# A change to a kernel

A Trainium2 kernel in raw Bass. Each change is traced through the code before it is run; then its result is given, and at the end why.

## The inputs

From the reference program:

~~~python
D_MODEL = 1024
BATCH = 1
SEQ = 256
DEPTH = 2
HEAD_DIM = 64
N_HEADS = 16
D_MIX = N_HEADS * HEAD_DIM
N_HEADS_A = 8
N_KV_A = 2
WINDOW = 128
N_HEADS_B = 4
MOBA_BLOCK = 256
MOBA_TOPK = 3
N_HEADS_C = 4
C_KV_LATENT = 128
N_IDX_HEADS = 4
IDX_DIM = 64
DSA_TOPK = 256
D_FF = 2816
N_BUCKETS = 32
MAX_DISTANCE = 128
RMS_EPS = 1e-6
Q_BLOCK = 128
A_Q = N_HEADS_A * HEAD_DIM
A_KV = N_KV_A * HEAD_DIM
B_QKV = N_HEADS_B * HEAD_DIM
C_Q = N_HEADS_C * HEAD_DIM
C_QIDX = N_IDX_HEADS * IDX_DIM
COL_SIZES = (A_Q, A_KV, A_KV, B_QKV, B_QKV, B_QKV, C_Q, C_KV_LATENT, C_QIDX, IDX_DIM, N_IDX_HEADS)
D_IN = A_Q + 2 * A_KV + 3 * B_QKV + C_Q + C_KV_LATENT + C_QIDX + IDX_DIM + N_IDX_HEADS
N_MIXERS = 2
N_CONV_LAYERS = (DEPTH + 1) // 2
N_ATTN_LAYERS = DEPTH // 2
CONV_WIDTH = 31
HEAD_DIM_2 = D_MODEL // N_HEADS
D_ATTN = N_HEADS * HEAD_DIM_2
BLOCK_Q = 128
LN_EPS = 1e-5
_first_inputs = second_inputs
_narrow_inputs = second_inputs
ATTN_WIDTH = N_HEADS * HEAD_DIM
def setup_inputs(seed=0):
    out = dict(first_inputs(seed))
    for name, value in second_inputs(seed + 1).items():
        if name != "x":
            out[name + "_2"] = value
    for name, value in third_inputs(seed + 2).items():
        if name != "x":
            out[name + "_3"] = value
    return out
def setup_inputs(seed=0):
    import zlib
    import numpy as np
    out = dict(_drawn_inputs(seed))
    spreads = {}
    factors = {'l0_attn_norm_3': 8.0,
     'l0_w_in_3': 3.757,
     'l0_cmp_pe_k_3': 8.0,
     'l0_cmp_w1_k_3': 8.0,
     'l0_cmp_w2_k_3': 8.0,
     'l0_cmp_pe_v_3': 64.0,
     'l0_cmp_w1_v_3': 8.0,
     'l0_cmp_w2_v_3': 7.749,
     'l0_w_out_3': 3.55,
     'l0_ffn_norm_3': 8.0,
     'l0_peer_wq_3': 8.0,
     'l0_peer_keys_3': 8.0,
     'l0_peer_u_3': 8.0,
     'l0_peer_v_3': 8.0,
     'l1_attn_norm_3': 8.0,
     'l1_w_in_3': 3.092,
     'l1_f_bias_3': 64.0,
     'l1_w_out_3': 3.064,
     'l1_ffn_norm_3': 22.883,
     'l1_peer_wq_3': 8.0,
     'l1_peer_keys_3': 8.0,
     'l1_peer_u_3': 8.0,
     'l1_peer_v_3': 8.0,
     'final_norm_3': 7.846}
    for name, (base, spread) in spreads.items():
        noise = np.random.default_rng([zlib.crc32(name.encode()), seed]).standard_normal(out[name].shape)
        drawn = base * np.exp(spread * noise) if base else spread * noise
        out[name] = __import__('jax').numpy.asarray(drawn.astype(out[name].dtype))
    for name, factor in factors.items():
        out[name] = (out[name] * factor).astype(out[name].dtype)
    return out
~~~

## The kernel

This version passes the check below. Parts that the changes do not touch are left out, as marked.

~~~python
import itertools
import math
from contextlib import ExitStack
import numpy as np
import concourse.bass as bass
from concourse import mybir
F32 = mybir.dt.float32
F32R = mybir.dt.float32r
U32 = mybir.dt.uint32
BF16 = mybir.dt.bfloat16
ALU = mybir.AluOpType
ACT = mybir.ActivationFunctionType
AX_X = mybir.AxisListType.X
P = 128
T = 256
TT = T // P
D = 1024
DC = D // P
# ... lines 19 to 21 left out
FF = 2816
FC = FF // P
# ... lines 24 to 34 left out
PH = 8
# ... lines 36 to 38 left out
HALF = ROUNDS // 2
# ... lines 40 to 61 left out
    half = np.float32(HD // 2)
# ... lines 63 to 89 left out
CONST_W = _at
VECTORS = [(f"ffn1_norm{l}", 8) for l in range(2)] + [(f"mix_norm{l}", 8) for l in range(2)] \
    + [(f"ffn2_norm{l}", 8) for l in range(2)] + [("final_norm", 8)] + [(f"kv_norm{l}", 1) for l in range(2)] \
    + [(f"g2_{l}_{n}", 8) for l in range(2) for n in range(3)] + [("final_g2", 8)] \
# ... lines 94 to 105 left out
HIDDEN_W = FC * 2 * T
class Signal:
    def __init__(self, ctx, nc, name, step=1):
        self.sem = ctx.enter_context(nc.semaphore(name))
        self.step, self.count, self.start = step, 0, 0
    def up(self):
        self.count += self.step
# ... lines 113 to 118 stand in the diff
    def __init__(self, nc, dram, out, ctx, plan):
        self.nc, self.dram, self.out, self.plan = nc, dram, out, plan
        self.signals = []
        at = -(-nc.sbuf_base // 64) * 64
        end = nc.sbuf_usable_end // 64 * 64
        def sbuf(name, width, dt=F32, alias=None):
            nonlocal at
            place = at if alias is None else alias
            if alias is None:
# ... lines 128 to 130 left out
        def signal(name, step=1):
            self.signals.append(Signal(ctx, nc, name, step))
            return self.signals[-1]
        psum = ctx.enter_context(nc.psum_tensor("psum", [P, 8 * BANK], F32))
        self.banks = [psum[:, i * BANK:(i + 1) * BANK] for i in range(8)]
        self.bank_pairs = [psum[:, 2 * i * BANK:2 * (i + 1) * BANK].rearrange("p (e k) -> p e k", e=2) for i in range(4)]
        places = [at + 4 * SLAB * i for i in range(RING)]
        self.slabs = [sbuf(f"slab{i}", SLAB) for i in range(RING)]
        self.low = [sbuf(f"slab_low{i}", SLAB, F32R, place) for i, place in enumerate(places)]
        self.high = [sbuf(f"slab_high{i}", SLAB, F32R) for i in range(PARTS)]
        self.x = sbuf("x", DC * T).rearrange("p (c t) -> p c t", t=T)
        self.h = sbuf("h_parts", DC * 2 * T, F32R).rearrange("p (c a t) -> p c a t", a=2, t=T)
        self.consts = sbuf("consts", CONST_W)
# ... lines 144 to 151 left out
        self.rounded, self.slab_done = signal("slab_rounded"), signal("slab_done")
        self.rest = signal("slab_rest")
        self.x_done = signal("x_done")
        self.squared, self.squares_added = signal("squared"), signal("squares_added")
        self.summed, self.meaned, self.rooted = signal("squares_summed"), signal("mean_ready"), signal("root_ready")
        self.scaled, self.h_rounded, self.h_ready = signal("scaled"), signal("h_rounded"), signal("h_ready")
        self.evacuated = signal("evacuated")
        self.dve_step, self.act_step, self.pool_step, self.pe_step = (signal(f"{e}_step") for e in ("dve", "act", "pool", "pe"))
        self.up_scaled, self.gated, self.multiplied = signal("up_scaled"), signal("gated"), signal("multiplied")
        self.up_copied, self.up_added, self.pair_done = signal("up_copied"), signal("up_added"), signal("pair_done")
# ... lines 162 to 198 left out
        self.first_pair = 0 if before in ("ffn", None) else 1
        self.sum_bank = self.banks[1 if before == "ffn" and stage != "ffn" else 7]
    def x_ready(self, j):
        if self.x_done.start == 0:
            return self.small, 32
        return self.x_done, self.x_done.start - 3 + j
    def const(self, name):
        at, width, rows = CONST_AT[name]
        return self.consts[0:rows, at:at + width]
    def vec(self, name, k=0, n=1):
        at = VEC_AT[name][0]
        return self.vectors[:, at + k:at + k + n]
# ... lines 211 to 242 left out
    v.seconds, v.both, v.acts = k.carve(2, 2, T), k.carve(2, 2, T), k.carve(2, T)
# ... lines 244 to 263 left out
        for pair in range(NP):
# ... lines 265 to 276 left out
    v.jobs = [(v.qi[:, 0:2, :], 0), (v.qi[:, 2:4, :], 0)] + [(v.q[:, 2 * j:2 * j + 2, :], 0) for j in range(4)] \
# ... lines 278 to 306 left out
    v.jobs = [(v.q[:, 2 * j:2 * j + 2, :], 0) for j in range(4)] + [(v.keys[:, 2 * j:2 * j + 2, :], 0) for j in range(4)] \
# ... lines 308 to 331 left out
    v.jobs = [(dst[:, 2 * j:2 * j + 2, :], 0) if dst is not v.v else (v.v[:, :, j * T:(j + 1) * T], T) for j in range(4) for dst in (v.q, v.keys, v.v)]
# ... lines 333 to 352 left out
    v.jobs = [("rope", v.kc, 0), ("into", v.vc, 0)]
# ... lines 354 to 396 left out
    v.firsts = k.carve(2, BATCH, P)
# ... lines 398 to 400 left out
    v.chosen, v.q, v.at = k.carve(TT, 3, NSEL), k.carve(2, T), k.carve(2, TT, TOPK, dt=U32)
    v.best, v.found, v.index = k.carve(2, 4, TOPK), k.carve(2, 4, TOPK, dt=U32), k.carve(2, 4, TOPK)
    v.part, v.ranks, v.small = k.carve(4, TOPK, dt=U32), k.carve(4, TOPK), k.carve(TT, 3, PH)
    v.tops = [v.chosen[:, i, 2, :].rearrange("p (h j) -> p h j", h=PH) for i in range(TT)]
    v.seq = peer_order()
# ... lines 406 to 422 left out
class TensorE:
    def __init__(self, k):
        self.k, self.slab = k, 0
    def take(self):
        k = self.k
        n = self.slab
        self.slab += 1
        k.nc.tensor.wait_ge(k.rest.sem, n + 1)
        return k.high[n % PARTS], k.low[n % RING]
    def product(self, out, lhs, rhs, first, last, **options):
        nc = self.k.nc
        nc.tensor.matmul(out, lhs[0], rhs[0], start=first, stop=False, **options)
        nc.tensor.matmul(out, lhs[0], rhs[1], start=False, stop=False, **options)
        return nc.tensor.matmul(out, lhs[1], rhs[0], start=False, stop=last, **options)
    def stage_enters(self, consts):
        k = self.k
        ready, value = k.x_ready(0)
        k.nc.tensor.wait_ge(ready.sem, value)
        if consts:
            k.nc.tensor.wait_ge(k.move.sem, 16)
    def x_read(self, j):
        ready, value = self.k.x_ready(j)
        self.k.nc.tensor.wait_ge(ready.sem, value)
    def norm(self, v):
        k, nc = self.k, self.k.nc
        bank = k.sum_bank
# ... lines 449 to 457 left out
    def project_slab(self, n, bank, by_token=0):
        k, nc = self.k, self.k.nc
        high, low = self.take()
        width = by_token or T
        w = [part[:, 0:DC * width].rearrange("p (k n) -> p k n", k=DC) for part in (high, low)]
        for half in range(2):
            for c in range(DC):
                if n == 0 and half == 0:
                    nc.tensor.wait_ge(k.h_ready.sem, k.h_ready.at(c + 1))
                h = k.h[:, c, 0, :], k.h[:, c, 1, :]
                cols = slice(half * P, (half + 1) * P)
                if by_token:
                    mm = self.product(bank[:, half * T:half * T + width], [part[:, cols] for part in h],
                                      [part[:, c, :] for part in w], c == 0, c == DC - 1)
                else:
                    mm = self.product(bank[:, half * T:(half + 1) * T], [part[:, c, cols] for part in w], h, c == 0, c == DC - 1)
        mm.then_inc(k.slab_done.up())
    def out_project(self, first_chunk):
        k, nc = self.k, self.k.nc
        for j in range(DC // 2):
            if j >= 2:
                nc.tensor.wait_ge(k.x_done.sem, k.x_done.at(j - 1))
            high, low = self.take()
            w = [part.rearrange("p (k n) -> p k n", k=DC) for part in (high, low)]
            bank = k.banks[j % 2]
            for half in range(2):
                for c in range(DC):
                    if j == 0 and half == 0:
                        nc.tensor.wait_ge(k.h_ready.sem, k.h_ready.at(first_chunk + c + 1))
                    cols = slice(half * P, (half + 1) * P)
                    mm = self.product(bank[:, half * T:(half + 1) * T], [part[:, c, cols] for part in w],
                                      (k.h[:, c, 0, :], k.h[:, c, 1, :]), c == 0, c == DC - 1)
            mm.then_inc(k.slab_done.up())
    def product_wide(self, out, lhs, rhs, first, last, **options):
        nc = self.k.nc
        nc.tensor.matmul(out, lhs[0], rhs, start=first, stop=False, **options)
        return nc.tensor.matmul(out[:, 0, :], lhs[1], rhs[:, 0, :], start=False, stop=last, **options)
    def ffn(self, v, first):
# ... lines 496 to 519 stand in the diff
                nc.tensor.matmul(k.banks[7][:, 0:T], k.const("ones"), v.squares[:, 0, :], start=True, stop=False)
                nc.tensor.matmul(k.banks[7][:, 0:T], k.const("ones"), v.squares[:, 1, :], start=False, stop=True).then_inc(k.summed.up())
            if f == 1 and first:
                nc.tensor.wait_ge(k.meaned.sem, k.meaned.at(1))
                self.bias_lines()
        for r in range(FC // 2):
            high, low = self.take()
            for e in range(2):
                f = 2 * r + e
                nc.tensor.wait_ge(k.hidden_ready.sem, k.hidden_ready.at(f + 1))
                for n in range(DC):
                    c = (n + 4 + 2 * k.first_pair) % DC if f == 0 else n
                    if f == 0 and n % 2 == 0:
                        nc.tensor.wait_ge(k.up_added.sem, k.up_added.at(FC - 3 + n // 2))
                    cols = slice(e * D + c * P, e * D + (c + 1) * P)
                    mm = self.product_wide(k.banks[c].rearrange("p (a t) -> p a t", a=2), (high[:, cols], low[:, cols]), k.hidden[:, f],
                                           f == 0, f == FC - 1)
                    if f == FC - 1 and c in (1, 3, 5):
                        mm.then_inc(k.pair_done.up())
            mm.then_inc(k.slab_done.up())
# ... lines 540 to 597 left out
        for n, (_, by_token) in enumerate(v.jobs):
# ... lines 599 to 633 left out
    def conv(self, v):
# ... lines 635 to 643 left out
        for m in range(CONV_ON_PE * TAPS):
            c, tap = DC - CONV_ON_PE + m // TAPS, m % TAPS
            bank = k.banks[4 + c % 2]
# ... lines 647 to 671 left out
        for n, (_, by_token) in enumerate(v.jobs):
# ... lines 673 to 675 left out
    def stick(self, v):
# ... lines 677 to 681 left out
        for part in range(2):
            for n in range(NP):
                hd = part * NP + n
                rows = slice(HD * (hd % 2), HD * (hd % 2) + HD)
                bank = k.banks[n % 2]
# ... lines 687 to 689 left out
                nc.tensor.matmul(bank[:, T:STICK_W], v.keys[rows, hd // 2, P:T], v.q[rows, hd // 2, P:T],
                                 start=True, stop=True).then_inc(k.scored.up())
            for n in range(NP):
                bank = k.banks[2 + n % 2]
                nc.tensor.wait_ge(k.masked.sem, k.masked.at(part * NP + n + 1))
                if n >= 2:
                    nc.tensor.wait_ge(k.summed_up.sem, k.summed_up.at(part * NP + n - 1))
                nc.tensor.matmul(bank[:, 0:T], k.const("later"), v.z[:, n, 0:T], start=True, stop=False, skip_group_check=True)
                nc.tensor.matmul(bank[:, P:T], k.const("ones"), v.z[:, n, T:STICK_W], start=False, stop=True, skip_group_check=True)
                nc.tensor.matmul(bank[:, T:STICK_W], k.const("later"), v.z[:, n, T:STICK_W], start=True, stop=True,
                                 skip_group_check=True).then_inc(k.suffixed.up())
            for pair in range(NP // 2):
                bank = k.banks[4 + pair % 2]
                at = part * NP // 2 + pair
                nc.tensor.wait_ge(k.powered.sem, k.powered.at(part * NP + 2 * pair + 2))
                if at >= 2:
                    nc.tensor.wait_ge(k.collected_act.sem, k.collected_act.at(at - 1))
                for e in range(2):
                    n = 2 * pair + e
                    hd = part * NP + n
                    rows = slice(HD * e, HD * e + HD)
                    nc.tensor.matmul(bank[rows, 0:T], v.v[:, 0, hd * HD:(hd + 1) * HD], v.beta[:, n, 0:T], start=True, stop=False,
                                     skip_group_check=True)
                    mm = nc.tensor.matmul(bank[rows, P:T], v.v[:, 1, hd * HD:(hd + 1) * HD], v.beta[:, n, T:STICK_W], start=False, stop=True,
                                          skip_group_check=True)
                mm.then_inc(k.valued.up())
            nc.tensor.wait_ge(k.collected_act.sem, k.collected_act.at((part + 1) * NP // 2))
        self.out_project(DC)
    def project_half(self, n, half, bank, by_token=0):
        k, nc = self.k, self.k.nc
        if half == 0:
# ... lines 721 to 730 stand in the diff
                                  [part[:, c, :] for part in w], c == 0, c == DC - 1)
            else:
                mm = self.product(bank[:, half * T:(half + 1) * T], [part[:, c, cols] for part in w], h, c == 0, c == DC - 1)
        if half == 1:
            mm.then_inc(k.slab_done.up())
    def mixed_half(self, v, j, e):
        k, nc = self.k, self.k.nc
        if e == 0:
            self.pair = self.take()
        high, low = self.pair
        nc.tensor.wait_ge(k.mixed_ready.sem, k.mixed_ready.at(2 * j + e + 1))
        mixed = v.mixed[:, 2 * j + e, 0, :], v.mixed[:, 2 * j + e, 1, :]
        for c in range(DC):
            cols = slice(e * D + c * P, e * D + (c + 1) * P)
            mm = self.product(k.banks[c // 2][:, (c % 2) * T:(c % 2 + 1) * T], (high[:, cols], low[:, cols]), mixed,
                              j == 0 and e == 0 and c % 2 == 0, j == DC // 2 - 1 and e == 1, skip_group_check=True)
        if e == 1:
            mm.then_inc(k.slab_done.up())
# ... lines 749 to 801 left out
            nc.tensor.wait_ge(k.evacuated.sem, k.evacuated.at(2 * (it["pair"] // 2) + 2))
# ... lines 803 to 836 left out
    def nsa(self, v):
# ... lines 838 to 841 left out
        for n, (kind, _, by_token) in enumerate(v.jobs):
# ... lines 843 to 861 left out
        for a in range(2):
            for g in range(2):
                for half in range(2):
                    high, low = self.take()
# ... lines 866 to 873 left out
                    mm.then_inc(k.slab_done.up())
# ... lines 875 to 950 left out
    def key_scores(self, v, hd):
        k, nc = self.k, self.k.nc
        bank = k.banks[6 + hd % 2]
# ... lines 954 to 963 left out
    def expert_up(self, r, e):
# ... lines 965 to 969 left out
        high, low = self.pair
# ... lines 971 to 974 left out
        if e == 1:
            mm.then_inc(k.slab_done.up())
    def expert_down(self, r, e):
# ... lines 978 to 981 left out
        high, low = self.pair
        at = FIRST_HIDDEN + 2 * (r % 2) + e
# ... lines 984 to 988 left out
        if e == 1:
            mm.then_inc(k.slab_done.up())
    def cross(self, v, b):
        k, nc = self.k, self.k.nc
        bank = k.banks[6 + b % 2]
# ... lines 994 to 999 left out
class ScalarE:
    def __init__(self, k):
        self.k, self.slab = k, 0
    def round_slab(self):
# ... lines 1004 to 1010 left out
        if m >= PARTS:
            nc.scalar.wait_ge(k.slab_done.sem, m - PARTS + 1)
        nc.scalar.activation(k.high[m % PARTS][:, 0:width], k.slabs[m % RING][:, 0:width], ACT.Copy).then_inc(k.rounded.up())
    def stage_enters(self, consts):
        k = self.k
        ready, value = k.x_ready(0)
        k.nc.scalar.wait_ge(ready.sem, value)
        if consts:
            k.nc.scalar.wait_ge(k.move.sem, 16)
# ... lines 1020 to 1022 left out
    def norm(self, v):
        k, nc = self.k, self.k.nc
        for j in range(DC // 2):
            ready, value = k.x_ready(j)
            nc.scalar.wait_ge(ready.sem, value)
# ... lines 1028 to 1033 left out
    def normed_input(self, v):
        k, nc = self.k, self.k.nc
        self.norm(v)
        for c in range(DC):
            nc.scalar.wait_ge(k.scaled.sem, k.scaled.at(c + 1))
            nc.scalar.activation(k.h[:, c, 0, :], v.h[:, c, :], ACT.Copy).then_inc(k.h_rounded.up())
    def out_project(self, v, collected, first):
        k, nc = self.k, self.k.nc
        for c in range(DC):
            nc.scalar.wait_ge(collected.sem, collected.at(first + c + 1))
            nc.scalar.activation(k.h[:, c, 0, :], v.o[:, c, :], ACT.Copy).then_inc(k.h_rounded.up())
        for j in range(DC // 2):
            self.round_slab()
    def evacuate(self, n, dst, bank):
        k, nc = self.k, self.k.nc
        nc.scalar.wait_ge(k.slab_done.sem, k.slab_done.at(n + 1))
        nc.scalar.activation(dst, bank, ACT.Copy).then_inc(k.evacuated.up())
    def projected(self, n, by_token):
        return self.k.banks[n % 3].rearrange("p (a t) -> p a t", a=2)[:, :, 0:by_token or T]
    def ffn(self, v, gain, first):
        k, nc = self.k, self.k.nc
        self.stage_enters(False)
        if k.slab_done.start:
            nc.scalar.wait_ge(k.slab_done.sem, k.slab_done.start)
        for c in range(DC):
            ready, value = k.x_ready(c // 2)
            nc.scalar.wait_ge(ready.sem, value)
            nc.scalar.activation(k.h[:, c, 0, :], k.x[:, c, :], ACT.Copy, scale=k.vec(gain, c)).then_inc(k.h_rounded.up())
        for j in range(DC // 2):
            nc.scalar.activation(v.square[:, 2 * j:2 * j + 2, :], k.x[:, 2 * j:2 * j + 2, :], ACT.Square).then_inc(k.squared.up())
        for tick in range(FC + 2):
# ... lines 1065 to 1079 left out
            if tick < FC:
                f = tick
                nc.scalar.wait_ge(k.slab_done.sem, k.slab_done.at(f + 1))
                if f >= 2:
                    nc.scalar.wait_ge(k.up_added.sem, k.up_added.at(f - 1))
                nc.scalar.activation(v.seconds[:, f % 2], k.bank_pairs[(f + k.first_pair) % 4][:, :, T:2 * T], ACT.Copy).then_inc(k.up_copied.up())
# ... lines 1086 to 1109 left out
                nc.scalar.activation(v.o[:, it["pair"], it["tile"] * P:(it["tile"] + 1) * P], k.banks[6 + n % 2][:, 0:P],
                                     ACT.Copy).then_inc(k.collected_act.up())
    def mixer_one(self, v, l):
# ... lines 1113 to 1120 left out
        for n, (dst, by_token) in enumerate(v.jobs):
            self.round_slab()
            self.evacuate(n, dst, self.projected(n, by_token))
            if 2 <= n <= 5:
                for m in (2 * n - 4, 2 * n - 3):
# ... lines 1126 to 1129 left out
                    nc.scalar.activation(v.relus[:, m % 2, 0:keys], k.banks[4 + m % 2][:, 0:keys], ACT.Relu, scale=0.125).then_inc(k.cut.up())
# ... lines 1131 to 1142 left out
    def conv(self, v):
# ... lines 1144 to 1146 left out
        for c in range(DC):
            self.round_slab()
            bank = k.banks[c % 3].rearrange("p (a t) -> p a t", a=2)
            nc.scalar.wait_ge(k.slab_done.sem, k.slab_done.at(c + 1))
            if c >= 2:
                nc.scalar.wait_ge(k.conv_gated.sem, k.conv_gated.at(c - 1))
            nc.scalar.activation(v.sigmoids[:, c % 2, :], bank[:, 1, :], ACT.Sigmoid, bias=k.vec("b_pw1", DC + c)).then_inc(k.conv_sigmoid.up())
        for m in range(CONV_ON_PE * TAPS):
            c, tap = DC - CONV_ON_PE + m // TAPS, m % TAPS
            if m % 3 < 2:
                if m >= 4:
                    nc.scalar.wait_ge(k.tapped.sem, k.tapped.at(m - 3))
                nc.scalar.activation(v.diagonals[:, m % 4], k.const("ident"), ACT.Copy, scale=k.vec("w_dw", c * TAPS + tap)).then_inc(k.diagonal_act.up())
            if tap == TAPS - 1:
                nc.scalar.wait_ge(k.tapped.sem, k.tapped.at(m + 1))
                nc.scalar.activation(v.v[:, c, :], k.banks[4 + c % 2][:, 0:T], ACT.Identity, bias=k.vec("b_dw", c)).then_inc(k.conv_biased.up())
# ... lines 1163 to 1168 left out
        for c in range(DC):
            nc.scalar.wait_ge(k.scaled.sem, k.scaled.at(DC + c + 1))
            nc.scalar.activation(v.v[:, c, :], v.v[:, c, :], ACT.Silu, scale=k.vec("ln_g", c), bias=k.vec("ln_b", c)).then_inc(k.conv_activated.up())
            nc.scalar.wait_ge(k.conv_activated.sem, k.conv_activated.at(c + 1))
            nc.scalar.activation(k.h[:, c, 0, :], v.v[:, c, :], ACT.Copy).then_inc(k.h_rounded.up())
# ... lines 1174 to 1179 left out
    def stick(self, v):
# ... lines 1181 to 1184 left out
        for part in range(2):
            for n in range(NP):
                nc.scalar.wait_ge(k.kept.sem, k.kept.at(part * NP + n + 1))
                nc.scalar.activation(v.ez[:, n, :], v.z[:, n, :], ACT.Abs).then_inc(k.absd.up())
            nc.scalar.wait_ge(k.absd.sem, k.absd.at((part + 1) * NP))
            for n in range(0, NP, 2):
                nc.scalar.activation(v.ez[:, n:n + 2, :], v.ez[:, n:n + 2, :], ACT.Exp, scale=-1.0).then_inc(k.exps.up())
            for n in range(0, NP, 2):
                nc.scalar.wait_ge(k.exps.sem, k.exps.at(part * NP // 2 + n // 2 + 1))
                nc.scalar.activation(v.ez[:, n:n + 2, :], v.ez[:, n:n + 2, :], ACT.Ln, bias=1.0).then_inc(k.logs.up())
            for n in range(NP):
                nc.scalar.wait_ge(k.summed_up.sem, k.summed_up.at(part * NP + n + 1))
# ... lines 1197 to 1201 left out
            nc.scalar.wait_ge(k.collected_act.sem, k.collected_act.at((part + 1) * NP // 2))
        self.out_project(v, k.collected_act, 0)
    def early_input(self, v, gain):
        k, nc = self.k, self.k.nc
        if k.slab_done.start:
            nc.scalar.wait_ge(k.slab_done.sem, k.slab_done.start)
        for c in range(DC):
            ready, value = k.x_ready(c // 2)
            nc.scalar.wait_ge(ready.sem, value)
            nc.scalar.activation(k.h[:, c, 0, :], k.x[:, c, :], ACT.Copy, scale=k.vec(gain, c)).then_inc(k.h_rounded.up())
        for j in range(DC // 2):
            nc.scalar.activation(v.square[:, 2 * j:2 * j + 2, :], k.x[:, 2 * j:2 * j + 2, :], ACT.Square).then_inc(k.squared.up())
# ... lines 1214 to 1218 left out
            nc.scalar.activation(v.o[:, it["pair"], it["tile"] * P:(it["tile"] + 1) * P], k.banks[7][:, 0:P],
                                 ACT.Copy).then_inc(k.collected_act.up())
# ... lines 1221 to 1240 left out
    def fox(self, v):
# ... lines 1242 to 1245 left out
        for tick in range(2 * len(v.jobs) + DC + 1):
# ... lines 1247 to 1249 left out
            if half == 0 and 1 <= n <= len(v.jobs) and (n - 1) % 3 != 1:
                dst, by_token = v.jobs[n - 1]
                bank = k.banks[(n - 1) % 3].rearrange("p (a t) -> p a t", a=2)
                nc.scalar.wait_ge(k.slab_done.sem, k.slab_done.at(n))
# ... lines 1254 to 1262 left out
            if tick == 4:
# ... lines 1264 to 1266 left out
                nc.scalar.activation(v.soft, v.soft, ACT.Exp, scale=-1.0).then_inc(k.exps.up())
# ... lines 1268 to 1270 left out
    def nsa(self, v):
# ... lines 1272 to 1297 left out
        nc.scalar.wait_ge(k.slab_done.sem, k.slab_done.at(len(v.jobs) + 8))
# ... lines 1299 to 1366 left out
    def activate(self, v, r):
        k, nc = self.k, self.k.nc
        nc.scalar.wait_ge(k.slab_done.sem, k.slab_done.at(v.up_at[r] + 1))
        if r >= HALF + EXTRA:
            nc.scalar.wait_ge(k.hidden_ready.sem, k.hidden_ready.at(r - HALF - EXTRA + 1))
        at = v.place[r]
        nc.scalar.activation(v.hidden[:, at:at + 2, :], k.banks[4 + r % 2].rearrange("p (e t) -> p e t", e=2), ACT.Gelu_apprx_tanh).then_inc(k.activated.up())
    def separate(self, v, r):
        k, nc = self.k, self.k.nc
        if r >= 2:
            nc.scalar.wait_ge(k.slab_done.sem, k.slab_done.at(v.down_at[r - 2] + 1))
        nc.scalar.wait_ge(k.multiplied.sem, k.multiplied.at(BATCHES * (r // HALF + 1)))
        at, place = FIRST_HIDDEN + 2 * (r % 2), v.place[r]
        nc.scalar.activation(k.hidden[:, at:at + 2, 0, :], v.hidden[:, place:place + 2, :], ACT.Copy).then_inc(k.hidden_rounded.up())
PIECES = 14
# ... lines 1382 to 1387 stand in the diff
        if m == len(k.plan):
            return
        self.slab += 1
        width = k.width(m)
        nc.vector.wait_ge(k.rounded.sem, m + 1)
        nc.vector.tensor_tensor(k.low[m % RING][:, 0:width], k.slabs[m % RING][:, 0:width], k.high[m % PARTS][:, 0:width],
                                ALU.subtract).then_inc(k.rest.up())
    def then(self, instruction):
        k = self.k
        instruction.then_inc(k.dve_step.up())
# ... lines 1398 to 1403 stand in the diff
            k.nc.vector.wait_ge(k.move.sem, 16)
    def inverse_root(self, rstd, sums, summed, n):
        k, nc = self.k, self.k.nc
# ... lines 1407 to 1410 left out
    def norm_stage(self, v, gain):
        k, nc = self.k, self.k.nc
        self.stage_enters(True)
        self.inverse_root(v.rstd, k.sum_bank[:, 0:T], 1, D)
        for c in range(DC):
            nc.vector.scalar_tensor_tensor(out=k.x[:, c, :], in0=k.x[:, c, :], scalar=k.vec(gain, c), in1=v.rstd,
                                           op0=ALU.mult, op1=ALU.mult).then_inc((k.x_done if c % 2 else k.dve_step).up())
    def normed_input(self, v, gain):
        k, nc = self.k, self.k.nc
        self.inverse_root(v.rstd, k.sum_bank[:, 0:T], 1, D)
        for c in range(DC):
            nc.vector.scalar_tensor_tensor(out=v.h[:, c, :], in0=k.x[:, c, :], scalar=k.vec(gain, c), in1=v.rstd,
# ... lines 1423 to 1425 left out
    def h_rest(self, c, src, first=0):
        k, nc = self.k, self.k.nc
        nc.vector.wait_ge(k.h_rounded.sem, k.h_rounded.at(first + c + 1))
        nc.vector.tensor_tensor(k.h[:, c, 1, :], src, k.h[:, c, 0, :], ALU.subtract).then_inc(k.h_ready.up())
    def out_project(self, v, base, bias=None):
        k, nc = self.k, self.k.nc
        for j in range(DC // 2):
            self.rest_slab()
            both = k.x[:, 2 * j:2 * j + 2, :]
            bank = k.banks[j % 2].rearrange("p (a t) -> p a t", a=2)
            nc.vector.wait_ge(k.slab_done.sem, k.slab_done.at(base + j + 1))
            if bias is None:
                nc.vector.tensor_tensor(both, bank, both, ALU.add).then_inc(k.x_done.up())
                continue
            for a in range(2):
                x = k.x[:, 2 * j + a, :]
                add = nc.vector.scalar_tensor_tensor(out=x, in0=bank[:, a, :], scalar=k.vec(bias, 2 * j + a), in1=x, op0=ALU.add, op1=ALU.add)
            add.then_inc(k.x_done.up())
# ... lines 1444 to 1463 stand in the diff
            if tick == 0:
                self.inverse_root(v.rstd, k.sum_bank[:, 0:T], 1, D)
            if tick == 1 and first:
                self.bias_lines()
            if tick >= 2:
# ... lines 1469 to 1471 left out
                nc.vector.tensor_tensor(k.hidden[:, f, 1, :], act, k.hidden[:, f, 0, :], ALU.subtract).then_inc(k.hidden_ready.up())
            if 1 <= tick <= FC:
                f = tick - 1
                both = v.both[:, f % 2]
# ... lines 1476 to 1478 left out
                nc.vector.tensor_tensor(v.acts[:, f % 2, :], both[:, 1], both[:, 0], ALU.mult).then_inc(k.multiplied.up())
            if tick < FC:
                f = tick
                both = v.both[:, f % 2]
                nc.vector.wait_ge(k.up_copied.sem, k.up_copied.at(f + 1))
                if f >= 2:
                    nc.vector.wait_ge(k.multiplied.sem, k.multiplied.at(f - 1))
                nc.vector.tensor_tensor(both, k.bank_pairs[(f + k.first_pair) % 4][:, :, 0:T], v.seconds[:, f % 2], ALU.add).then_inc(k.up_added.up())
                nc.vector.wait_ge(k.up_added.sem, k.up_added.at(f + 1))
# ... lines 1488 to 1505 stand in the diff
        nc.vector.memset(b.table[32:33, :], MASKED).then_inc(k.table_filled.up())
        nc.vector.wait_ge(k.lines_made.sem, 1)
        nc.vector.tensor_copy(b.line_a[0:8, :], k.banks[6][0:8, 0:384])
# ... lines 1509 to 1514 left out
    def attention(self, v):
        k, nc = self.k, self.k.nc
        for stage, n in attention_order(len(v.items), (SHIFT, NORMALISE, COLLECT)):
# ... lines 1518 to 1520 left out
            if stage == SHIFT:
# ... lines 1522 to 1526 left out
                nc.vector.scalar_tensor_tensor(out=p, in0=k.bank_pairs[n % 2][:, :, 0:keys], scalar=HD ** -0.5, in1=it["bias"],
# ... lines 1528 to 1551 left out
                dst = v.o[:, it["pair"], it["tile"] * P:(it["tile"] + 1) * P]
                nc.vector.wait_ge(k.valued.sem, k.valued.at(n + 1))
                if it["add"] >= 0:
                    nc.vector.wait_ge(k.collected_dve.sem, k.collected_dve.at(it["add"] + 1))
# ... lines 1556 to 1617 left out
    def conv(self, v):
# ... lines 1619 to 1623 left out
        for c in range(DC):
            self.rest_slab()
            bank = k.banks[c % 3].rearrange("p (a t) -> p a t", a=2)
# ... lines 1627 to 1647 left out
        for j in range(DC // 2):
            both = v.v[:, 2 * j:2 * j + 2, :]
            nc.vector.tensor_tensor(both, both, mean, ALU.subtract).then_inc(k.centred.up())
# ... lines 1651 to 1659 left out
    def stick(self, v):
        k, nc = self.k, self.k.nc
        self.stage_enters(True)
# ... lines 1663 to 1667 left out
        for part in range(2):
            for n in range(NP):
                nc.vector.wait_ge(k.scored.sem, k.scored.at(part * NP + n + 1))
                nc.vector.tensor_scalar(v.z[:, n, :], k.banks[n % 2][:, 0:STICK_W], HD ** -0.5, None, ALU.mult).then_inc(k.kept.up())
            for n in range(NP):
                nc.vector.wait_ge(k.logs.sem, k.logs.at(part * NP // 2 + n // 2 + 1))
                self.then(nc.vector.scalar_tensor_tensor(out=v.beta[:, n, :], in0=v.z[:, n, :], scalar=0.0, in1=v.ez[:, n, :],
                                                         op0=ALU.min, op1=ALU.subtract))
                self.then(nc.vector.tensor_tensor(v.z[:, n, :], v.beta[:, n, :], v.z[:, n, :], ALU.subtract))
                nc.vector.tensor_tensor(v.z[:, n, 0:P], v.z[:, n, 0:P], strict, ALU.mult)
                nc.vector.tensor_tensor(v.z[:, n, T:STICK_W], v.z[:, n, T:STICK_W], strict, ALU.mult).then_inc(k.masked.up())
                if n >= 1:
                    self.add_suffix(v, part, n - 1)
            self.add_suffix(v, part, NP - 1)
            nc.vector.wait_ge(k.collected_act.sem, k.collected_act.at((part + 1) * NP // 2))
# ... lines 1683 to 1685 left out
    def add_suffix(self, v, part, m):
        k, nc = self.k, self.k.nc
        nc.vector.wait_ge(k.suffixed.sem, k.suffixed.at(part * NP + m + 1))
# ... lines 1689 to 1698 stand in the diff
        nc.vector.tensor_scalar(v.rstd, k.banks[7][:, 0:T + TT], 1.0 / D, EPS, ALU.mult, ALU.add).then_inc(k.meaned.up())
        nc.vector.wait_ge(k.rooted.sem, k.rooted.at(1))
        nc.vector.reciprocal(v.rstd, v.rstd).then_inc(k.rooted.up())
        nc.vector.wait_ge(k.rooted.sem, k.rooted.at(2))
        self.then(nc.vector.tensor_scalar(v.scales, v.rstd[:, T:T + TT], HD ** -0.5, None, ALU.mult))
    def shift(self, v, tick):
        k, nc = self.k, self.k.nc
        for n in starting(v, tick - 1):
# ... lines 1707 to 1714 left out
            nc.vector.scalar_tensor_tensor(out=p, in0=k.bank_pairs[2][:, :, 0:keys], scalar=it["scale"], in1=it["bias"],
# ... lines 1716 to 1742 left out
    def mixed_rest(self, v, tick):
        k, nc = self.k, self.k.nc
        for n in starting(v, tick - 4):
            it = v.items[n]
            if it["tile"] == 1:
                nc.vector.wait_ge(k.mixed_rounded.sem, k.mixed_rounded.at(it["pair"] + 1))
                nc.vector.tensor_tensor(v.mixed[:, it["pair"], 1, :], v.o[:, it["pair"], :], v.mixed[:, it["pair"], 0, :],
# ... lines 1750 to 1756 stand in the diff
        for tick in range(2 * len(v.jobs) + DC + 1):
            n, half = tick // 2, tick % 2
            self.shift(v, tick)
# ... lines 1760 to 1774 left out
            if tick == 4:
                nc.vector.wait_ge(k.gates_made.sem, k.gates_made.at(2))
                self.then(nc.vector.tensor_tensor(v.f, k.banks[3][0:NH, 0:T], v.rstd[0:NH, 0:T], ALU.mult))
                nc.vector.tensor_scalar(v.f, v.f, k.vec("f_bias")[0:NH, :], None, ALU.add).then_inc(k.kept.up())
            if half == 0 and 1 <= n <= len(v.jobs) and (n - 1) % 3 == 1:
                bank = k.banks[(n - 1) % 3].rearrange("p (a t) -> p a t", a=2)
                nc.vector.wait_ge(k.slab_done.sem, k.slab_done.at(n))
                nc.vector.tensor_tensor(v.jobs[n - 1][0], bank, v.rstd[:, 0:T].unsqueeze(1).to_broadcast([P, 2, T]), ALU.mult).then_inc(k.columns_scaled.up())
            if tick == 5:
                nc.vector.wait_ge(k.logs.sem, k.logs.at(1))
                self.then(nc.vector.scalar_tensor_tensor(out=v.f, in0=v.f, scalar=0.0, in1=v.soft, op0=ALU.min, op1=ALU.subtract))
                at = CONST_AT["ones"][0]
                ones = k.consts[0:NH, at:at + 1].to_broadcast([NH, T])
# ... lines 1788 to 1794 stand in the diff
        self.normed_input(v, "l0_attn_norm")
        sin = k.const("sin").unsqueeze(1).to_broadcast([P, 2, T])
        turns = 0
        for n, (kind, dst, _) in enumerate(v.jobs):
            self.rest_slab()
            if kind == "into":
                continue
# ... lines 1802 to 1821 left out
        for a in range(2):
            for g in range(2):
                whole = v.blocks[:, a, g, :].rearrange("p (l c) -> p l c", c=NCMP)
                nc.vector.wait_ge(k.blocks_rounded.sem, k.blocks_rounded.at(2 * a + g + 1))
                nc.vector.tensor_tensor(v.parted[a][:, g, :, 1, :], whole, v.parted[a][:, g, :, 0, :], ALU.subtract).then_inc(k.blocks_ready.up())
# ... lines 1827 to 1832 left out
        for i in range(TT):
# ... lines 1834 to 1843 left out
            nc.vector.tensor_tensor(sv, sv, v.cmp_stats[:, i, 0, :].unsqueeze(2).to_broadcast([P, NH, 16]), ALU.subtract).then_inc(k.cmp_shifted.up())
# ... lines 1845 to 1858 left out
    def peer(self, v, l):
# ... lines 1860 to 1863 left out
        slabs, done = PH + HALF, 0
        for n in range(slabs):
            self.rest_slab()
            due = PIECES * PH * max(n - 1, 0) // (slabs - 3)
            for _ in itertools.islice(pieces, max(due - done, 0)):
                done += 1
        for _ in pieces:
# ... lines 1871 to 1893 left out
                if BATCHES + b + 2 < 2 * BATCHES:
                    self.one_hots(v, BATCHES + b + 2)
        for r in range(HALF, ROUNDS):
# ... lines 1897 to 1903 stand in the diff
            cut = slice(8 * half, 8 * half + 8)
            for r in range(n):
                got = nc.vector.max(values(r, cut), rows(r))
# ... lines 1907 to 1916 left out
    def choose(self, v, hd):
# ... lines 1918 to 1922 left out
        for i in range(TT):
            pair = nc.vector.tensor_tensor(
# ... lines 1925 to 1930 left out
        halves = v.part.rearrange("p (i a) j -> p i a j", a=2)
        nc.vector.tensor_scalar(halves[:, :, 0, :], v.at[:, b], 4, None, ALU.logical_shift_right)
        self.then(nc.vector.tensor_scalar(halves[:, :, 1, :], v.at[:, b], 15, None, ALU.bitwise_and))
        self.then(nc.vector.tensor_copy(v.ranks, v.part))
# ... lines 1935 to 1948 left out
    def weigh(self, v):
# ... lines 1950 to 1953 left out
        for i in range(TT):
            nc.vector.tensor_tensor(v.tops[i], v.tops[i], v.small[:, i, 2, :].unsqueeze(2).to_broadcast([P, PH, TOPK]), ALU.subtract).then_inc(k.gate_shifted.up())
# ... lines 1956 to 1962 left out
        half, t0 = b // BATCHES, b % BATCHES * BATCH
# ... lines 1964 to 1975 left out
    def multiply(self, v, b):
        k, nc = self.k, self.k.nc
        half, t0 = b // BATCHES, b % BATCHES * BATCH
# ... lines 1979 to 1983 left out
        for first, place, n in runs:
            rows = v.hidden[:, place:place + n, t0:t0 + BATCH]
            done = nc.vector.tensor_tensor(rows, gates[:, first:first + n, :], rows, ALU.mult)
        done.then_inc(k.multiplied.up())
    def separate(self, v, r):
        k, nc = self.k, self.k.nc
        at, place = FIRST_HIDDEN + 2 * (r % 2), v.place[r]
        nc.vector.wait_ge(k.hidden_rounded.sem, k.hidden_rounded.at(r + 1))
        nc.vector.tensor_tensor(k.hidden[:, at:at + 2, 1, :], v.hidden[:, place:place + 2, :], k.hidden[:, at:at + 2, 0, :],
                                ALU.subtract).then_inc(k.hidden_ready.up())
class GpSimd:
    def __init__(self, k):
        self.k = k
    def stage_enters(self, consts):
        k = self.k
        ready, value = k.x_ready(0)
        k.nc.gpsimd.wait_ge(ready.sem, value)
        if consts:
            k.nc.gpsimd.wait_ge(k.move.sem, 16)
# ... lines 2003 to 2034 left out
    def conv(self, v):
# ... lines 2036 to 2038 left out
        for m in range(CONV_ON_PE * TAPS):
            c, tap = DC - CONV_ON_PE + m // TAPS, m % TAPS
            if m % 3 == 2:
                if m >= 4:
                    nc.gpsimd.wait_ge(k.tapped.sem, k.tapped.at(m - 3))
                nc.gpsimd.tensor_scalar(v.diagonals[:, m % 4], k.const("ident"), k.vec("w_dw", c * TAPS + tap), None, ALU.mult).then_inc(k.diagonal_pool.up())
# ... lines 2045 to 2058 left out
        for n, (kind, dst, _) in enumerate(v.jobs):
# ... lines 2060 to 2071 left out
class SyncE:
    def __init__(self, k):
        self.k = k
    def load_slabs(self):
        k, nc = self.k, self.k.nc
        for m, (name, j) in enumerate(k.plan):
            if m >= RING:
                nc.sync.wait_ge(k.slab_done.sem, m - RING + 1)
            nc.sync.dma_start(k.slabs[m % RING][:, 0:k.width(m)], k.dram[name][j]).then_inc(k.arrived[m % RING].up(), 16)
    def store(self):
        k, nc = self.k, self.k.nc
        nc.sync.wait_ge(k.x_done.sem, k.x_done.count)
        nc.sync.dma_start(k.out, k.x).then_inc(k.stored.up(), 16)
        nc.sync.wait_ge(k.stored.sem, k.stored.count)
def program(nc, dram, out, ctx, stages):
# ... lines 2087 to 2091 left out
    nc.gpsimd.dma_start(k.consts, dram["consts"]).then_inc(k.move.up(), 16)
    sp.load_slabs()
    for _ in range(AHEAD):
        act.round_slab()
        dve.rest_slab()
    before = None
    for stage, *args in stages:
        k.begin(stage, before)
        before = stage
# ... lines 2101 to 2140 left out
        if stage == "fox":
            v = fox_views(k)
            pe.fox(v)
# ... lines 2144 to 2149 stand in the diff
    for stage, *args in stages:
        if stage == "ffn":
            plan += [(args[1], f) for f in range(FC)] + [(args[2], r) for r in range(FC // 2)]
        if stage == "peer":
# ... lines 2154 to 2188 left out
def layout(i):
    a = {}
    a["x"] = np.ascontiguousarray(i["x"][0].T.reshape(DC, P, T).transpose(1, 0, 2))
    consts = np.zeros((P, CONST_W), np.float32)
    for name, (at, width, rows) in CONST_AT.items():
        consts[0:rows, at:at + width] = CONST[name]
    a["consts"] = consts
    vec = {}
# ... lines 2197 to 2207 left out
        vec[n] = columns(i[src][0])
# ... lines 2209 to 2225 left out
        up = i["w_kv_up_c"][l]
# ... lines 2227 to 2281 left out
~~~

## The check

Each version is built for the chip and then run in the instruction-level simulator with its race detector on. The run must end, and the outputs must be finite and agree with the reference within bounds. A version can fail by a data race, a semaphore race, a deadlock, NaN or inf, wrong values, a read of memory that it has not written, or a refusal by the build. The simulator fills memory that was never written with NaN and refuses most reads of bytes that still belong to an earlier tile.

## Change 1, to the kernel above

~~~diff
--- before.py
+++ after.py
@@ -113,6 +113,8 @@
         return self.sem
     def at(self, n):
         return self.start + n * self.step
+    def later(self, n):
+        self.count += n * self.step
 class Views:
     pass
 class Machine:
@@ -496,24 +498,37 @@
         k, nc = self.k, self.k.nc
         self.stage_enters(False)
         for f in range(FC):
-            high, low = self.take()
-            w = [part.rearrange("p (a k n) -> p a k n", a=2, k=DC) for part in (high, low)]
+            if f >= 2:
+                w = [part.rearrange("p (a k n) -> p a k n", a=2, k=DC) for part in self.take()]
             at = (f + k.first_pair) % 4
             pair = k.bank_pairs[at].rearrange("p e (a t) -> p e a t", a=2)
             if f >= 4:
                 nc.tensor.wait_ge(k.up_added.sem, k.up_added.at(f - 3))
             else:
-                self.x_read(3 if k.first_pair and at == 0 else at)
+                self.x_read(3 if k.first_pair and at == 0 or f >= 2 else at)
             if f < 4 and at == 3:
                 nc.tensor.wait_ge(k.meaned.sem, k.meaned.at(1))
                 if first:
                     nc.tensor.wait_ge(k.lines_copied.sem, 1)
-            for a in range(2):
-                for c in range(DC):
-                    if f == 0 and a == 0:
-                        nc.tensor.wait_ge(k.h_ready.sem, k.h_ready.at(c + 1))
-                    mm = self.product_wide(pair[:, a], [part[:, a, c, :] for part in w], k.h[:, c], c == 0, c == DC - 1)
-            mm.then_inc(k.slab_done.up())
+            if f == 0:
+                firsts = [[part.rearrange("p (a k n) -> p a k n", a=2, k=DC) for part in self.take()] for _ in range(2)]
+                pairs = [k.bank_pairs[g + k.first_pair].rearrange("p e (a t) -> p e a t", a=2) for g in range(2)]
+                for step in range(DC + 2):
+                    if step < DC:
+                        nc.tensor.wait_ge(k.h_ready.sem, k.h_ready.at(step + 1))
+                    for g in range(2):
+                        c = step - 2 * g
+                        if not 0 <= c < DC:
+                            continue
+                        for a in range(2):
+                            mm = self.product_wide(pairs[g][:, a], [part[:, a, c, :] for part in firsts[g]], k.h[:, c], c == 0, c == DC - 1)
+                        if c == DC - 1:
+                            mm.then_inc(k.slab_done.up())
+            if f >= 2:
+                for a in range(2):
+                    for c in range(DC):
+                        mm = self.product_wide(pair[:, a], [part[:, a, c, :] for part in w], k.h[:, c], c == 0, c == DC - 1)
+                mm.then_inc(k.slab_done.up())
             if f == 0:
                 nc.tensor.wait_ge(k.squares_added.sem, k.squares_added.at(3))
                 nc.tensor.wait_ge(k.move.sem, 16)
@@ -721,10 +736,17 @@
             self.pair = self.take()
         width = by_token or T
         w = [part[:, 0:DC * width].rearrange("p (k n) -> p k n", k=DC) for part in self.pair]
+        if n == 0:
+            for c in range(DC) if half == 0 else ():
+                nc.tensor.wait_ge(k.h_ready.sem, k.h_ready.at(c + 1))
+                for a in range(2):
+                    mm = self.product(bank[:, a * T:(a + 1) * T], [part[:, c, a * P:(a + 1) * P] for part in w], (k.h[:, c, 0, :], k.h[:, c, 1, :]),
+                                      c == 0 and a == 0, c == DC - 1, skip_group_check=True)
+            if half == 0:
+                mm.then_inc(k.slab_done.up())
+            return
         cols = slice(half * P, (half + 1) * P)
         for c in range(DC):
-            if n == 0 and half == 0:
-                nc.tensor.wait_ge(k.h_ready.sem, k.h_ready.at(c + 1))
             h = k.h[:, c, 0, :], k.h[:, c, 1, :]
             if by_token:
                 mm = self.product(bank[:, half * T:half * T + width], [part[:, cols] for part in h],
@@ -1382,6 +1404,11 @@
 class VectorE:
     def __init__(self, k):
         self.k, self.slab = k, 0
+        self.finish = lambda j: None
+    def finish_x(self):
+        for j in range(DC // 2):
+            self.finish(j)
+        self.finish = lambda j: None
     def rest_slab(self):
         k, nc = self.k, self.k.nc
         m = self.slab
@@ -1398,6 +1425,8 @@
         k.nc.vector.wait_ge(k.dve_step.sem, k.dve_step.count)
     def stage_enters(self, consts):
         k = self.k
+        if consts:
+            self.finish_x()
         ready, value = k.x_ready(0)
         k.nc.vector.wait_ge(ready.sem, value)
         if consts:
@@ -1444,20 +1473,19 @@
     def split_mixed(self, v):
         for c in range(DC):
             self.h_rest(c, v.o[:, c, :], DC)
-    def add_down(self, scale, slabs):
-        k, nc = self.k, self.k.nc
-        nc.vector.wait_ge(k.slab_done.sem, k.slab_done.at(slabs))
-        for j in range(DC // 2):
+    def add_down(self, slabs):
+        k, nc = self.k, self.k.nc
+        all_done = k.slab_done.at(slabs)
+        def finish(j):
             both = k.x[:, 2 * j:2 * j + 2, :]
-            nc.vector.scalar_tensor_tensor(out=both, in0=k.banks[j].rearrange("p (a t) -> p a t", a=2), scalar=scale, in1=both,
-                                           op0=ALU.mult, op1=ALU.add).then_inc(k.x_done.up())
+            if j == 0:
+                nc.vector.wait_ge(k.slab_done.sem, all_done)
+            nc.vector.tensor_tensor(both, k.banks[j].rearrange("p (a t) -> p a t", a=2), both, ALU.add).then_inc(k.x_done.sem)
+        self.finish = finish
+        k.x_done.later(DC // 2)
     def ffn(self, v, gain, first):
         k, nc = self.k, self.k.nc
-        self.stage_enters(False)
-        for c in range(DC):
-            nc.vector.wait_ge(k.h_rounded.sem, k.h_rounded.at(c + 1))
-            nc.vector.scalar_tensor_tensor(out=k.h[:, c, 1, :], in0=k.x[:, c, :], scalar=k.vec(gain, c), in1=k.h[:, c, 0, :],
-                                           op0=ALU.mult, op1=ALU.subtract).then_inc(k.h_ready.up())
+        self.early_input(gain)
         for tick in range(FC + 2):
             if tick < FC:
                 self.rest_slab()
@@ -1488,18 +1516,21 @@
                 nc.vector.tensor_tensor(both, both, v.rstd.unsqueeze(1).to_broadcast([P, 2, T]), ALU.mult).then_inc(k.up_scaled.up())
         for r in range(FC // 2):
             self.rest_slab()
-        for j in range(DC // 2):
+        pair_done, all_done = [k.pair_done.at(j + 1) for j in range(3)], k.slab_done.at(FC + FC // 2)
+        def finish(j):
             both = k.x[:, 2 * j:2 * j + 2, :]
             if j < 3:
-                nc.vector.wait_ge(k.pair_done.sem, k.pair_done.at(j + 1))
+                nc.vector.wait_ge(k.pair_done.sem, pair_done[j])
             else:
-                nc.vector.wait_ge(k.slab_done.sem, k.slab_done.at(FC + FC // 2))
+                nc.vector.wait_ge(k.slab_done.sem, all_done)
             for a in range(2):
                 add = nc.vector.scalar_tensor_tensor(out=both, in0=k.bank_pairs[j][:, :, a * T:(a + 1) * T], scalar=0.5, in1=both,
                                                      op0=ALU.mult, op1=ALU.add)
                 if a == 0:
                     self.then(add)
-            add.then_inc(k.x_done.up())
+            add.then_inc(k.x_done.sem)
+        self.finish = finish
+        k.x_done.later(DC // 2)
     def bias_lines(self):
         k, nc = self.k, self.k.nc
         b = k.bias_views
@@ -1689,10 +1720,16 @@
         nc.vector.tensor_tensor(v.beta[:, m, :], k.banks[2 + m % 2][:, 0:STICK_W], v.beta[:, m, :], ALU.add).then_inc(k.summed_up.up())
     def early_input(self, gain):
         k, nc = self.k, self.k.nc
+        ready, value = k.x_ready(0)
+        if ready is not k.x_done:
+            nc.vector.wait_ge(ready.sem, value)
         for c in range(DC):
+            if c % 2 == 0:
+                self.finish(c // 2)
             nc.vector.wait_ge(k.h_rounded.sem, k.h_rounded.at(c + 1))
             nc.vector.scalar_tensor_tensor(out=k.h[:, c, 1, :], in0=k.x[:, c, :], scalar=k.vec(gain, c), in1=k.h[:, c, 0, :],
                                            op0=ALU.mult, op1=ALU.subtract).then_inc(k.h_ready.up())
+        self.finish = lambda j: None
     def early_root(self, v):
         k, nc = self.k, self.k.nc
         nc.vector.wait_ge(k.summed.sem, k.summed.at(1))
@@ -1750,7 +1787,6 @@
                                         ALU.subtract).then_inc(k.mixed_ready.up())
     def fox(self, v):
         k, nc = self.k, self.k.nc
-        self.stage_enters(False)
         self.early_input("l1_attn_norm")
         nc.vector.wait_ge(k.small.sem, k.small.at(1))
         nc.vector.tensor_tensor(v.w_f, v.w_f, k.vec("l1_attn_norm", 0, DC).unsqueeze(2).to_broadcast([P, DC, NH]), ALU.mult).then_inc(k.gates_made.up())
@@ -1788,7 +1824,7 @@
                 nc.vector.tensor_tensor_scan(v.c, ones, v.f, 0.0, ALU.mult, ALU.add).then_inc(k.opened.up())
             self.normalise(v, tick)
             self.mixed_rest(v, tick)
-        self.add_down(1.0, len(v.jobs) + DC // 2)
+        self.add_down(len(v.jobs) + DC // 2)
     def nsa(self, v):
         k, nc = self.k, self.k.nc
         self.stage_enters(True)
@@ -1897,7 +1933,7 @@
             if r + 1 < ROUNDS:
                 self.separate(v, r + 1)
             self.rest_slab()
-        self.add_down(1.0, len(v.seq))
+        self.add_down(len(v.seq))
     def top16(self, rows, values, where, n):
         nc = self.k.nc
         for half in range(2):
@@ -2144,6 +2180,7 @@
             act.fox(v)
             dve.fox(v)
             pool.fox(v)
+    dve.finish_x()
     sp.store()
 def plan_of(stages):
     plan = []
~~~

### Trace

1. Hunks, in order.
- `Signal.later(n)`: raises `count` with no instruction.
- TensorE `ffn`: slabs 0 and 1 are taken together at f = 0 and interleaved by chunk into `bank_pairs[first_pair]` and `bank_pairs[first_pair + 1]`. Touches `x_done`, `h_ready`, `rest`, `slab_done`, `high`.
- TensorE `project_half`: n = 0 does both halves at half 0, one bank, one `start`.
- VectorE `finish`, `finish_x`: deferred residual adds; `stage_enters(True)` runs them.
- VectorE `add_down`, tail of `ffn`: adds into `k.x` become closures; `x_done` is counted ahead by 4.
- VectorE `early_input`: runs `finish(c // 2)` before even chunks; `ffn` and `fox` lose `stage_enters(False)`.
- `program`: `dve.finish_x()` before `store`.

2. `x_done` counts. `later(4)` leaves `count` where four `up()` calls left it, so the next stage's `start` is unchanged. `x_ready(j)` gives `start - 3 + j`, met by `finish(j)`. The closures use `then_inc(k.x_done.sem)` and capture `pair_done`, `all_done` as numbers before `begin` moves the starts. `store` waits `x_done.count`, and `finish_x` before it emits any increments still deferred. The counts agree.

3. Which banks does the previous stage's tail still read? After `ffn`: `finish(j)` reads `bank_pairs[j]` (banks 2j, 2j+1), and `first_pair = 0`. After `add_down` or `out_project`: `first_pair = 1`; `add_down` reads `banks[j]`, j = 0..3; `out_project` reads `banks[j % 2]`.

4. Does f = 0 write the second pair before it is free? Case `first_pair = 0`: `x_read(0)`, then `pairs[0]` = banks 0, 1 from step 0. `pairs[1]` = banks 2, 3 starts at step 2 (c = 0), after `h_ready.at(3)`. ScalarE writes `h[:, 2, 0]` only after `x_ready(1)`, VectorE's `h_ready` 3 follows `h_rounded.at(3)`, so `finish(1)` has completed its read of banks 2, 3. That chain closes it.

5. Case `first_pair = 1`: at = 1, `x_read(1)`; `pairs[0]` = banks 2, 3, written at step 0 after `h_ready.at(1)`. `pairs[1]` = banks 4, 5 at step 2. After `out_project` banks 2 to 5 are not read by the tail. After `add_down`, `finish(2)` reads bank 2 and `finish(3)` reads bank 3. TensorE has waited only for `finish(1)` and `h_ready` 1.

6. Is that new? The old line was `x_read(3 if k.first_pair and at == 0 else at)`, also `x_read(1)` at f = 0, with all four adds back to back on VectorE, then the wait chain. In the old order VectorE issued the four adds, then waited `h_rounded.at(1)` and produced `h_ready` 1, so the increment of `h_ready` 1 came from an instruction behind add 3 on the same queue; the Trainium skill, PSUM — Partial Sum Buffer, calls the VectorE queue strict FIFO. That order kept the reads of banks 2, 3 ahead of the matmuls.

7. The new VectorE order in `early_input`: `finish(0)`, h0, h1, `finish(1)`, h2, h3, `finish(2)`, h4, h5, `finish(3)`, h6, h7. With an `ffn` stage directly after `add_down`, TensorE waits `x_read(1)` and `h_ready.at(1)`, then writes banks 2 and 3 at step 0 with `start=True`. `finish(2)` comes behind h2 and h3, each waiting on ScalarE. The matmuls overwrite bank 2 before `finish(2)` reads it: an unordered write and read.

8. Does such a sequence occur? `add_down` is called by `fox` and `peer` only. The stage list is left out. The input names give for the third model: `l0_attn_norm`, `l0_ffn_norm` with `l0_peer_*`, `l1_attn_norm` with `l1_f_bias`, `l1_peer_*`, `final_norm`. So the order is nsa, peer, fox, peer, final norm; its feed-forward is `peer`, not `ffn`. `add_down` is followed by `fox` (after peer 0), `peer` (after fox) and `norm_stage` (after peer 1). Step 7's sequence has no support in the names; an `ffn` with `first_pair = 1` follows `out_project` or `norm_stage`, whose `x_done` increments are immediate.

9. `fox` after `peer`. `finish(j)` reads `banks[j]`. TensorE job n uses `banks[n % 3]` (ScalarE and VectorE read `banks[(n - 1) % 3]` at `slab_done.at(n)`). Job 0 writes bank 0 after `h_ready.at(1)`, behind `finish(0)` via `x_ready(0)`. Its chunk loop waits `h_ready` up to 8, which follows `x_ready(3)`, so banks 1, 2, 3 are free before job 1. Other early writes, to bank 7 (`summed`) and bank 3 (`gates_made`), sit in lines left out; bank 7 is not read by `finish`.

10. Accumulation in job 0. Both halves share one bank. c = 0, a = 0 has `start=True` and clears the bits of the whole bank on all quadrants; a = 1's first matmul finds columns 256..511 clear and overwrites. The Trainium skill, PSUM — Partial Sum Buffer, lists this idiom for disjoint columns. Job 0 is `v.q`, `by_token` 0, so `width = T` fits `a * P` slices. `slab_done` rises once at half 0; half 1 emits nothing.

11. Two slabs held at f = 0: deadlock? The second `take` waits `rest >= n + 2` before any `slab_done` of this stage. VectorE's `rest_slab` calls of this stage come after `early_input`, so slab n + 1 must have been prepared earlier: this needs `AHEAD >= 2`, and `PARTS >= 2` by the wait `slab_done >= m - PARTS + 1`. The values are left out. The previous stage calls `rest_slab` once per slab, so slabs up to n + AHEAD − 1 are done in its tail, needing only its own `slab_done`.

12. Accumulation at f = 0: `pairs[g][:, a]` is one whole bank (2 × 256 fp32), four separate banks, each opened by `c == 0`. `slab_done` rises for g = 0 at step 7, g = 1 at step 9, matching `at(1)`, `at(2)`.

13. f = 1 with `first_pair = 1`: at = 2, no matmuls. f = 2: at = 3, `x_read(3)`, `meaned.at(1)`. `meaned` comes at VectorE tick 0 from `summed`, issued at f = 0 after step 9, needing `squares_added`, which follows ScalarE's squares; none waits on f ≥ 2. `rest_slab` at tick 0 needs ScalarE's `round_slab`, possibly waiting `slab_done` of slab 0, delivered at step 7. No cycle shows.

14. VectorE neighbours. h(c) reads `k.x[:, c]` written by `finish`; the wait on `h_rounded.at(c + 1)` follows ScalarE's wait on `x_done`. `finish` waits on TensorE signals of the previous stage only. `stick`, `nsa`, `norm_stage` call `stage_enters(True)`; the entries of `conv`, `peer` and mixer one on VectorE are left out. With `x_done.start == 0`, `early_input` still waits `small >= 32`.

15. Weighing. The race of step 7 needs a stage order that the input names do not give. The deadlock of step 11 needs `AHEAD` below 2, which no printed line shows. The riskiest new access is the write of `pairs[1]` over banks 2, 3 at step 2, closed by `wait_ge(k.h_ready.sem, k.h_ready.at(step + 1))`. The forecast is a pass.

Verdict before the run: it passes the check (chance of passing: 66 in 100).

### Result

The version passed the check. It also gave the right result on a Trainium2 chip.

## Why change 1 passed

A near version failed with a data race:

~~~text
PsumBankConflict: PSUM bank conflict (core 0): PE WRITE(psum) and the earlier DVE READ(psum) both use PSUM bank 2, partitions 0-31, and nothing orders them: the earlier instruction is DVE instruction #489 and engine PE is only synchronized with DVE instructions through #487.
[cut]
~~~

From that version to this one:

~~~diff
--- before.py
+++ after.py
@@ -514,7 +514,11 @@
                 firsts = [[part.rearrange("p (a k n) -> p a k n", a=2, k=DC) for part in self.take()] for _ in range(2)]
                 pairs = [k.bank_pairs[g + k.first_pair].rearrange("p e (a t) -> p e a t", a=2) for g in range(2)]
-                for c in range(DC):
-                    nc.tensor.wait_ge(k.h_ready.sem, k.h_ready.at(c + 1))
+                for step in range(DC + 2):
+                    if step < DC:
+                        nc.tensor.wait_ge(k.h_ready.sem, k.h_ready.at(step + 1))
                     for g in range(2):
+                        c = step - 2 * g
+                        if not 0 <= c < DC:
+                            continue
                         for a in range(2):
                             mm = self.product_wide(pairs[g][:, a], [part[:, a, c, :] for part in firsts[g]], k.h[:, c], c == 0, c == DC - 1)
~~~

The most exposed access is the early write of `pairs[1]` in TensorE's `ffn`. After an `ffn` stage `first_pair` is 0, so `pairs[1]` is banks 2 and 3, which the deferred `finish(1)` still reads. Before the change, `x_read` at f = 1 guarded that write; it now comes after it.

The line `c = step - 2 * g` closes the gap. Slab 1 starts at step 2, behind `h_ready.at(3)`. That increment follows `h_rounded.at(3)`, and ScalarE writes chunk 2 only after `x_ready(1)`, which the last add of `finish(1)` raises.

The near version ran both slabs at c = 0 behind `h_ready.at(1)`, which covers only `finish(0)`. VectorE's order is chunk 0, chunk 1, `finish(1)`. The message names bank 2, a read at #489 and synchronisation through #487, which fits that spacing: #487 is likely chunk 0's `h_ready` instruction, #489 likely the first add of `finish(1)`.

The deciding rule is the message's: a write and a read of one bank by two engines need an order. The Trainium skill, PSUM — Partial Sum Buffer, agrees: such an overlap raises a collision error.

The trace's second fault, `ffn` directly after `add_down`, stands in the passing code: step 0 would write banks 2 and 3 behind `x_read(1)` and `h_ready.at(1)`, neither of which follows `finish(2)` or `finish(3)`. The stage list likely lacks that order (not run).

The trace in hindsight. Step 4 decided it, and step 15 named the same wait. Step 14 is false in "waits on TensorE signals of the previous stage only": the `finish` of `ffn` also waits on `dve_step` through `self.then(add)`; nothing follows from it.

Step 8 guessed the stage order from input names; steps 9, 11 and 14 rested partly on left-out lines. Step 11 does not show that `AHEAD >= 2` is needed, and step 15 repeats the claim. `early_input` waits on nothing from this stage's TensorE, so with `AHEAD` at 1 the `rest_slab` at tick 0 could still supply the second slab, provided ScalarE's left-out `round_slab` comes before its waits on TensorE. The pass settles `PARTS` at 2 or more but not `AHEAD`, and shows no race of step 7's kind in the stages run. One access went unchecked: in an `ffn` that follows an `ffn`, the sums go into bank 7, which `finish(3)` reads; `h_ready.at(8)` at step 7 follows `x_ready(3)` and closes it.

To carry over. When PSUM evacuations are deferred into the next stage while matmuls are pulled earlier, list for each bank the first new write and follow its waits back to the increment of the deferred read of that same bank, once for each stage that can precede.
